# A change to a kernel

A Trainium2 kernel in Tile. Each change is traced through the code before it is run; then its result is given, and at the end why.

## The reference

~~~python
import jax, jax.numpy as jnp
from jax import lax
import numpy as np
D_MODEL = 1024
BATCH = 1
SEQ = 2048
DEPTH = 1
CHUNK = 64
Q_BLOCK = 128
EPS = 1e-6
SB_HEADS = 8
SB_HEAD_DIM = 64
SB_WIDTH = SB_HEADS * SB_HEAD_DIM
MLA_HEADS = 8
MLA_NOPE_DIM = 64
MLA_ROPE_DIM = 32
MLA_V_DIM = 64
MLA_Q_LORA = 384
MLA_KV_LORA = 256
MLA_QK_DIM = MLA_NOPE_DIM + MLA_ROPE_DIM
MLA_WIDTH = MLA_HEADS * MLA_V_DIM
ROPE_THETA = 10000.0
N_BRANCH = 2
IN_SPLIT_SIZES = (SB_WIDTH, SB_WIDTH, SB_WIDTH, SB_WIDTH,
                  MLA_Q_LORA, MLA_KV_LORA, MLA_ROPE_DIM, MLA_WIDTH,
                  N_BRANCH * D_MODEL)
IN_COLS = sum(IN_SPLIT_SIZES)
kernel_name = "hybrid_stickbreaking_mla_gated_block"
def rmsnorm(x, g):
    x32 = x.astype(jnp.float32)
    inv = lax.rsqrt(jnp.mean(x32 * x32, axis=-1, keepdims=True) + EPS)
    return (x32 * inv).astype(x.dtype) * g
def rope_tables(seq_len):
    half = MLA_ROPE_DIM // 2
    inv_freq = ROPE_THETA ** (-jnp.arange(half, dtype=jnp.float32) / half)
    ang = jnp.arange(seq_len, dtype=jnp.float32)[:, None] * inv_freq[None, :]
    return jnp.cos(ang), jnp.sin(ang)
def apply_rope(x, cos, sin):
    half = x.shape[-1] // 2
    x32 = x.astype(jnp.float32)
    x1, x2 = x32[..., :half], x32[..., half:]
    c, s = cos[None, :, None, :], sin[None, :, None, :]
    return jnp.concatenate([x1 * c - x2 * s, x1 * s + x2 * c], axis=-1).astype(x.dtype)
def to_query_blocks(q):
    b, s, h, d = q.shape
    return q.reshape(b, s // Q_BLOCK, Q_BLOCK, h, d).transpose(1, 0, 3, 2, 4)
def from_query_blocks(o):
    nb, b, h, qb, d = o.shape
    return o.transpose(1, 0, 3, 2, 4).reshape(b, nb * qb, h, d)
def stick_breaking_attention(q, k, v):
    seq_len = q.shape[1]
    scale = q.shape[-1] ** -0.5
    key_pos = jnp.arange(seq_len)
    qb = to_query_blocks(q)
    def block(args):
        q_blk, i = args
        q_pos = i * Q_BLOCK + jnp.arange(Q_BLOCK)
        z = jnp.einsum("bhqd,bshd->bhqs", q_blk, k).astype(jnp.float32) * scale
        strict = key_pos[None, :] < q_pos[:, None]
        log_beta = jax.nn.log_sigmoid(z)
        log_1m = jnp.where(strict, jax.nn.log_sigmoid(-z), 0.0)
        later = lax.cumsum(log_1m, axis=3, reverse=True) - log_1m
        w = jnp.where(strict, jnp.exp(log_beta + later), 0.0)
        return jnp.einsum("bhqs,bshd->bhqd", w.astype(v.dtype), v)
    o = lax.map(block, (qb, jnp.arange(qb.shape[0])))
    return from_query_blocks(o)
def chunk_causal_softmax_attention(q, k, v):
    seq_len = q.shape[1]
    scale = q.shape[-1] ** -0.5
    key_chunk = jnp.arange(seq_len) // CHUNK
    qb = to_query_blocks(q)
    def block(args):
        q_blk, i = args
        q_chunk = (i * Q_BLOCK + jnp.arange(Q_BLOCK)) // CHUNK
        allowed = key_chunk[None, :] <= q_chunk[:, None]
        z = jnp.einsum("bhqd,bshd->bhqs", q_blk, k).astype(jnp.float32) * scale
        p = jax.nn.softmax(jnp.where(allowed, z, -jnp.inf), axis=-1)
        return jnp.einsum("bhqs,bshd->bhqd", p.astype(v.dtype), v)
    o = lax.map(block, (qb, jnp.arange(qb.shape[0])))
    return from_query_blocks(o)
def setup_inputs(seed: int = 0) -> dict:
    key = jax.random.key(seed)
    ks = jax.random.split(key, 16)
    f32 = jnp.float32
    def nrm(k, shape, fan_in):
        return jax.random.normal(k, shape, f32) * (fan_in ** -0.5)
    def gain(k, n):
        return 1.0 + 0.01 * jax.random.normal(k, (DEPTH, n), f32)
    return {
        "x": jax.random.normal(ks[0], (BATCH, SEQ, D_MODEL), f32),
        "norm_in_g": gain(ks[1], D_MODEL),
        "w_in": nrm(ks[2], (DEPTH, D_MODEL, IN_COLS), D_MODEL),
        "b_gate": 0.1 * jax.random.normal(ks[3], (DEPTH, N_BRANCH * D_MODEL), f32),
        "q_norm_g": gain(ks[4], MLA_Q_LORA),
        "w_q_up": nrm(ks[5], (DEPTH, MLA_Q_LORA, MLA_HEADS * MLA_QK_DIM), MLA_Q_LORA),
        "kv_norm_g": gain(ks[6], MLA_KV_LORA),
        "w_kv_up": nrm(ks[7], (DEPTH, MLA_KV_LORA, MLA_HEADS * (MLA_NOPE_DIM + MLA_V_DIM)), MLA_KV_LORA),
        "w_o_sb": nrm(ks[8], (DEPTH, SB_WIDTH, D_MODEL), SB_WIDTH),
        "w_o_mla": nrm(ks[9], (DEPTH, MLA_WIDTH, D_MODEL), MLA_WIDTH),
        "w_out": nrm(ks[10], (DEPTH, D_MODEL, D_MODEL), D_MODEL),
        "norm_f_g": 1.0 + 0.01 * jax.random.normal(ks[11], (D_MODEL,), f32),
    }
def reference(x, norm_in_g, w_in, b_gate, q_norm_g, w_q_up, kv_norm_g, w_kv_up,
              w_o_sb, w_o_mla, w_out, norm_f_g):
    b, s, _ = x.shape
    cos, sin = rope_tables(s)
    offsets = [int(o) for o in np.cumsum(IN_SPLIT_SIZES)[:-1]]
    for l in range(DEPTH):
        h = rmsnorm(x, norm_in_g[l])
        proj = jnp.einsum("bsd,de->bse", h, w_in[l])
        (q_sb, k_sb, v_sb, gate_sb, c_q, c_kv, k_rope,
         gate_mla, gate_logits) = jnp.split(proj, offsets, axis=-1)
        o_sb = stick_breaking_attention(
            q_sb.reshape(b, s, SB_HEADS, SB_HEAD_DIM),
            k_sb.reshape(b, s, SB_HEADS, SB_HEAD_DIM),
            v_sb.reshape(b, s, SB_HEADS, SB_HEAD_DIM)).reshape(b, s, SB_WIDTH)
        y_sb = jnp.einsum("bsc,cd->bsd", o_sb * jax.nn.silu(gate_sb), w_o_sb[l])
        q = jnp.einsum("bsr,re->bse", rmsnorm(c_q, q_norm_g[l]), w_q_up[l])
        q = q.reshape(b, s, MLA_HEADS, MLA_QK_DIM)
        q_nope, q_rope = q[..., :MLA_NOPE_DIM], q[..., MLA_NOPE_DIM:]
        q_rope = apply_rope(q_rope, cos, sin)
        kv = jnp.einsum("bsr,re->bse", rmsnorm(c_kv, kv_norm_g[l]), w_kv_up[l])
        kv = kv.reshape(b, s, MLA_HEADS, MLA_NOPE_DIM + MLA_V_DIM)
        k_nope, v_mla = kv[..., :MLA_NOPE_DIM], kv[..., MLA_NOPE_DIM:]
        k_rope = apply_rope(k_rope[:, :, None, :], cos, sin)
        q_full = jnp.concatenate([q_nope, q_rope], axis=-1)
        k_full = jnp.concatenate(
            [k_nope, jnp.broadcast_to(k_rope, (b, s, MLA_HEADS, MLA_ROPE_DIM))], axis=-1)
        o_mla = chunk_causal_softmax_attention(q_full, k_full, v_mla).reshape(b, s, MLA_WIDTH)
        y_mla = jnp.einsum("bsc,cd->bsd", o_mla * jax.nn.silu(gate_mla), w_o_mla[l])
        g = jax.nn.sigmoid(gate_logits + b_gate[l]).reshape(b, s, N_BRANCH, D_MODEL)
        merged = g[:, :, 0, :] * y_sb + g[:, :, 1, :] * y_mla
        x = x + jnp.einsum("bsd,de->bse", merged, w_out[l])
    return rmsnorm(x, norm_f_g)
_drawn_inputs = setup_inputs
def setup_inputs(seed=0):
    import zlib
    import numpy as np
    out = dict(_drawn_inputs(seed))
    spreads = {}
    factors = {'norm_in_g': 8.0, 'b_gate': 7.292, 'q_norm_g': 8.0, 'kv_norm_g': 8.0, 'norm_f_g': 5.653}
    for name, (base, spread) in spreads.items():
        noise = np.random.default_rng([zlib.crc32(name.encode()), seed]).standard_normal(out[name].shape)
        drawn = base * np.exp(spread * noise) if base else spread * noise
        out[name] = __import__('jax').numpy.asarray(drawn.astype(out[name].dtype))
    for name, factor in factors.items():
        out[name] = (out[name] * factor).astype(out[name].dtype)
    return out
~~~

## The kernel

This version passes the check below. Parts that the changes do not touch are left out, as marked.

~~~python
from contextlib import ExitStack
import numpy as np
import concourse.bass as bass
import concourse.tile as tile
from concourse import mybir
F32 = mybir.dt.float32
F16 = mybir.dt.float16
AF = mybir.ActivationFunctionType
ALU = mybir.AluOpType
AX = mybir.AxisListType
P = 128
S = 2048
D = 1024
NB = S // P
KD = D // P
H = 8
WB = 384
EPS = 1e-6
HS = 2.0 ** 10
WS = 2.0 ** 14
PS = 2.0 ** 14
QS = 2.0 ** -20
TINY = 1e-30
NEG = -3.0e38
PLAN = [17] * 8 + [8] * 7 + [4]
SCALES = ("g", 5)
EARLY = 4
LEAD = 7
FIRST = 0
def block_kernel(tc, x, norm_in_g, w_in, w_ck, b_gate, q_norm_g, w_q_up, kv_norm_g, w_kv_up,
                 w_o_sb, w_o_mla, w_out, norm_f_g, rope, out):
    nc = tc.nc
    V, A, G, T, SP = nc.vector, nc.scalar, nc.gpsimd, nc.tensor, nc.sync
    with ExitStack() as ctx:
        const = ctx.enter_context(tc.tile_pool(name="const", bufs=1))
        big = ctx.enter_context(tc.tile_pool(name="big", bufs=1))
        fctx = ctx.enter_context(ExitStack())
        wfp = fctx.enter_context(tc.tile_pool(name="wfp", bufs=2, side="right"))
        wctx = fctx.enter_context(ExitStack())
        wst = wctx.enter_context(tc.tile_pool(name="wst", bufs=2, side="right"))
        sm = ctx.enter_context(tc.tile_pool(name="sm", bufs=6))
        dram = ctx.enter_context(tc.tile_pool(name="dram", bufs=1, space=bass.MemoryType.DRAM))
        qk_d = [dram.tile([P, 4, NB, 128], F16, name=f"qkd{b}") for b in range(H // 2)]
        v_d = [dram.tile([P, 2, NB, 128], F16, name=f"vd{b}") for b in range(H // 2)]
        mq_d = [dram.tile([P, 4, NB, 2, 128], F16, name=f"mqd{g}") for g in range(2)]
        mk_d = dram.tile([P, NB, H + 1, 128], F16, name="mkd")
        mv_d = dram.tile([P, NB, H, 128], F16, name="mvd")
        o_d = dram.tile([P, NB, 1024], F32, name="od")
        g_d = [dram.tile([P, 3072], F32, name=f"gd{i}") for i in range(NB)]
        g_in = const.tile([P, KD], F32, name="g_in")
        g_q = const.tile([P, 3], F32, name="g_q")
        g_kv = const.tile([P, 2], F32, name="g_kv")
        rp = const.tile([P, NB, 64], F32, name="rp")
        mhalf = const.tile([P, 1], F32, name="mhalf")
# ... lines 55 to 58 left out
        def largest_square(g, n, name):
            a = const.tile([P, 1], F32, name=name)
            t = const.tile([P, n], F32, name=name + "t")
            V.tensor_tensor(out=t, in0=g, in1=g, op=ALU.mult)
            V.tensor_reduce(out=a, in_=t, axis=AX.X, op=ALU.max)
            return a
# ... lines 65 to 67 left out
        wjunk = const.tile([P, 1024], mybir.dt.bfloat16, name="wjunk")
        def inv_rms(ssq, c1, c0, f):
            V.tensor_scalar(out=f, in0=ssq, scalar1=c1, scalar2=c0, op0=ALU.mult, op1=ALU.add)
            G.tensor_tensor(out=f, in0=f, in1=mhalf, op=ALU.pow)
        def bound_of(ss, g2, m, rm):
            V.tensor_reduce(out=m, in_=ss, axis=AX.X, op=ALU.add)
            if g2 is not None:
                V.tensor_tensor(out=m, in0=m, in1=g2, op=ALU.mult)
            G.partition_all_reduce(m, m, P, bass.bass_isa.ReduceOp.max)
            V.tensor_scalar(out=m, in0=m, scalar1=TINY, scalar2=None, op0=ALU.max)
            G.tensor_tensor(out=rm, in0=m, in1=mhalf, op=ALU.pow)
            V.tensor_tensor(out=m, in0=m, in1=rm, op=ALU.mult)
        def weight_tiles(kk, n):
            t = wst.tile([P, 3072], F32, name="w", tag="w")
            return [t[:, 1536 * a:1536 * (a + 1)].bitcast(F16)[:, 0:kk * n].rearrange("p (k c) -> p k c", c=n) for a in range(2)]
        def prep_w(src, kk, n, g, g2, name):
            m = const.tile([P, 1], F32, name=f"m_{name}")
            am = sm.tile([P, KD], F32, name="am", tag="am")
            kh = 4 if kk == 8 else kk
            st = []
            for k0 in range(0, kk, kh):
                s = wfp.tile([P, 4 * WB], F32, name="wf", tag="wf")[:, 0:kh * n].rearrange("p (k c) -> p k c", c=n)
                SP.dma_start(out=s, in_=src[:, k0:k0 + kh, :])
                for k in range(0, kh, 2):
                    A.activation(out=wjunk[:, 0:2 * n], in_=s[:, k:k + 2, :].rearrange("p k c -> p (k c)"), func=AF.Square,
                                 accum_out=am[:, (k0 + k) // 2:(k0 + k) // 2 + 1])
                st.append(s)
            gs = sm.tile([P, KD], F32, name="gs", tag="gs")
            rm = sm.tile([P, 1], F32, name="rm", tag="rm")
            bound_of(am[:, 0:kk // 2], g2, m, rm)
            V.tensor_scalar(out=gs[:, 0:kk], in0=g, scalar1=rm, scalar2=WS, op0=ALU.mult, op1=ALU.mult)
            hi, lo = weight_tiles(kk, n)
            for k in range(kk):
                s = st[k // kh][:, k % kh, :]
                A.activation(out=hi[:, k, :], in_=s, func=AF.Copy, scale=gs[:, k:k + 1])
                V.scalar_tensor_tensor(out=lo[:, k, :], in0=s, scalar=gs[:, k:k + 1], in1=hi[:, k, :],
                                       op0=ALU.mult, op1=ALU.subtract)
            return hi, lo, m
        def split(src, scale, hi, lo):
            A.activation(out=hi, in_=src, func=AF.Copy, scale=scale)
            V.scalar_tensor_tensor(out=lo, in0=src, scalar=scale, in1=hi, op0=ALU.mult, op1=ALU.subtract)
        def gemm(ps, xh, xl, wh, wl, kk, first=True, last=True):
            for k in range(kk):
                T.matmul(out=ps, lhsT=xh(k), rhs=wh(k), start=(k == 0), stop=False)
                T.matmul(out=ps, lhsT=xh(k), rhs=wl(k), start=False, stop=False)
                T.matmul(out=ps, lhsT=xl(k), rhs=wh(k), start=False, stop=(k == kk - 1))
        tps = []
        with ExitStack() as tctx:
            actx = tctx.enter_context(ExitStack())
            pctx = tctx.enter_context(ExitStack())
            pmm = pctx.enter_context(tc.tile_pool(name="pmm", bufs=2, space=bass.MemoryType.PSUM, side="right"))
            psum = actx.enter_context(tc.tile_pool(name="psum", bufs=2, space=bass.MemoryType.PSUM))
            un = actx.enter_context(tc.tile_pool(name="un", bufs=3))
            kvp = actx.enter_context(tc.tile_pool(name="kvp", bufs=3))
            one = actx.enter_context(tc.tile_pool(name="one", bufs=1))
            rctx = wctx.enter_context(ExitStack())
            mctx = wctx.enter_context(ExitStack())
            rows = rctx.enter_context(tc.tile_pool(name="rows", bufs=2, side="right"))
            more = []
            count = [0]
            def ps_mm():
                return pmm.tile([P, 512], F32, name="mm", tag="mm")
            def ps_z():
                return psum.tile([P, 1024], F32, name="z", tag="z")
            def ps_av():
                return psum.tile([P, 512], F32, name="av", tag="av")
            hT = [big.tile([P, 2 * KD, S // 2], F16, name=f"hT{a}", tag=f"big{a}") for a in range(2)]
            junk = rows.tile([P, WB], mybir.dt.bfloat16, name="junk", bufs=1)
            def u_tile():
                return un.tile([P, 1032], F32, name="U", tag="U")
            def b_tile():
                return un.tile([P, 1032], F32, name="B", tag="B")
            def hl_tile(n):
                count[0] += 1
                pool, bufs = (more[0], 3) if more and count[0] % 5 % 2 == 0 else (un, 2)
                return pool.tile([P, 2048], F16, name="hl", tag="hl", bufs=bufs)[:, 0:2 * n]
            def hlT_tile():
                pool, bufs = (more[0], 3) if more and count[0] % 5 % 2 == 0 else (un, 2)
                return pool.tile([P, 16, 128], F16, name="hlT", tag="hlT", bufs=bufs)
            def norm_x(i):
                xt = (b_tile() if i % 2 else u_tile())[:, 0:1024]
                SP.dma_start(out=xt, in_=x[i * P:(i + 1) * P, :])
                hl = (hlT_tile().rearrange("p a c -> p (a c)") if i % 2 else hl_tile(1024))
                ssq = sm.tile([P, 1], F32, name="ssq", tag="ssq")
                f = sm.tile([P, 1], F32, name="f", tag="f")
                A.activation(out=hl[:, 0:1024], in_=xt, func=AF.Square, accum_out=ssq)
                inv_rms(ssq, HS ** -2 / D, EPS * HS ** -2, f)
                split(xt, f, hl[:, 0:1024], hl[:, 1024:2048])
                SP.dma_start_transpose(out=hT[i // 8][:, :, i % 8 * P:(i % 8 + 1) * P], in_=hl)
            def proj(ps, i, wh, wl):
                hi = hT[i // 8][:, :, i % 8 * P:(i % 8 + 1) * P]
                gemm(ps, lambda k: hi[:, k, :], lambda k: hi[:, KD + k, :],
                     lambda k: wh[:, k, :], lambda k: wl[:, k, :], KD)
            def sb_prep(hp):
                wh, wl, m = prep_w(w_in[hp], KD, WB, g_in, g2_in, f"sb{hp}")
                zc = const.tile([P, 1], F32, name=f"zc{hp}")
                nzc = const.tile([P, 1], F32, name=f"nzc{hp}")
                of = const.tile([P, 1], F32, name=f"of{hp}")
                V.tensor_scalar(out=zc, in0=m, scalar1=m, scalar2=2.0 ** -11, op0=ALU.mult, op1=ALU.mult)
                V.tensor_scalar(out=nzc, in0=zc, scalar1=-1.0, scalar2=None, op0=ALU.mult)
                V.tensor_scalar(out=of, in0=m, scalar1=2.0 ** -4 / PS, scalar2=None, op0=ALU.mult)
                return wh, wl, zc, nzc, of
            def sb_project(hp, pre):
                wh, wl = pre[0:2]
                for i in range(NB):
                    ps = ps_mm()[:, 0:WB]
                    proj(ps, i, wh, wl)
                    if i % 2 == 0:
                        r = rows.tile([P, 1536], F16, name="r", tag="r", bufs=3)
                    rv = r.rearrange("p (a i l c) -> p a i l c", a=6, i=2, l=2)
                    split(ps.rearrange("p (a c) -> p a c", a=6), QS, rv[:, :, i % 2, 0, :], rv[:, :, i % 2, 1, :])
                    if i % 2:
                        rt = rows.tile([P, 9, 128], F16, name="rt", tag="rt", bufs=3)
# ... lines 181 to 186 left out
            def av_chunk(av, hl, vt, blk0, n, first, last):
                nb = n // P
                t = hlT_tile()
                SP.dma_start_transpose(out=t[:, 0:2 * nb, :], in_=hl)
                for j in range(nb):
                    v = vt[blk0 // 8][:, blk0 % 8 + j, :]
                    T.matmul(out=av[:, 0:64], lhsT=t[:, j, :], rhs=v[:, 0:64],
                             start=(first and j == 0), stop=False)
                    T.matmul(out=av[:, 0:64], lhsT=t[:, j, :], rhs=v[:, 64:128], start=False, stop=False)
                    T.matmul(out=av[:, 0:64], lhsT=t[:, nb + j, :], rhs=v[:, 0:64],
                             start=False, stop=(last and j == nb - 1))
            def o_group(col):
                cur = {}
                def put(av, f, i):
                    if i % 4 == 0:
                        cur["t"] = kvp.tile([P, 4, 64], F32, name="ot", tag="ot", bufs=2)
                    o = cur["t"][:, i % 4, :]
                    A.activation(out=o, in_=av[:, 0:64], func=AF.Copy, scale=f)
                    if i % 4 == 3:
                        (A if col == 960 else SP).dma_start(out=o_d[:, i - 3:i + 1, col:col + 64], in_=cur["t"])
                return put
            def kv_tiles(ks, vs):
                kt, vt = [], []
                for src, dst, nm in ((ks, kt, "kt"), (vs, vt, "vt")):
                    for a in range(2):
                        t = kvp.tile([P, 8, 128], F16, name=nm, tag=nm, bufs=3)
                        SP.dma_start(out=t, in_=src[:, 8 * a:8 * a + 8, :])
                        dst.append(t)
                return kt, vt
            def chunks(i):
                L = S - i * P
                return [(0, L)] if i >= 8 else [(0, L - 1024), (L - 1024, 1024)]
            def scores(z, kt, stats, b0, n, extra=None):
                subs = [(s, min(512, n - s)) for s in range(0, n, 512)]
                mats = [(st, kt) for st in stats] + ([extra] if extra else [])
                for a, (st, mv) in enumerate(mats):
                    half, o = mv[b0 // 8], b0 % 8
                    for s, c in subs:
                        T.matmul(out=z[:, s:s + c], lhsT=st,
                                 rhs=half[:, o + s // P:o + (s + c) // P, :].rearrange("p a b -> p (a b)"),
                                 start=(a == 0), stop=(a == len(mats) - 1))
            def load_q(src, q, swapped):
                G.dma_start(out=q, in_=src)
                G.dma_start(out=swapped[0:64], in_=src[64:128])
                G.dma_start(out=swapped[64:128], in_=src[0:64])
            def sb_units(h, pre):
                zc, nzc, of = pre[2:5]
                kt, vt = kv_tiles(qk_d[h // 2][:, h % 2], v_d[h // 2][:, h % 2])
                put = o_group(h * 64)
                for i in range(NB):
                    if i % 4 == 0:
                        qt4 = kvp.tile([P, 3, 4, 128], F16, name="qt", tag="qt", bufs=2)
                        load_q(qk_d[h // 2][:, 2 + h % 2, i:i + 4], qt4[:, 0], qt4[:, 1])
                    av = ps_av()
                    prev = None
                    cks = chunks(i)
                    for ci, (c0, n) in enumerate(cks):
                        z = ps_z()
                        scores(z, kt, [qt4[:, 0, i % 4, :], qt4[:, 1, i % 4, :]], i + c0 // P, n)
                        U, B = u_tile(), b_tile()
                        A.activation(out=U[:, 1:n + 1], in_=z[:, 0:n], func=AF.Sigmoid, scale=nzc)
                        A.activation(out=B[:, 0:n], in_=z[:, 0:n], func=AF.Sigmoid, scale=zc)
                        if ci == 0:
                            G.affine_select(out=U[:, 1:129], in_=U[:, 1:129], pattern=[[1, 128]], base=0,
                                            channel_multiplier=-1, compare_op=ALU.is_gt, fill=1.0)
                            G.affine_select(out=B[:, 0:128], in_=B[:, 0:128], pattern=[[1, 128]], base=0,
                                            channel_multiplier=-1, compare_op=ALU.is_gt, fill=0.0)
                            G.memset(U[:, 0:1], PS)
                        else:
                            V.tensor_copy(out=U[:, 0:1], in_=prev)
                        V.tensor_tensor_scan(out=U[:, 1:n + 1], data0=U[:, 1:n + 1], data1=U[:, 1:n + 1],
                                             initial=U[:, 0:1], op0=ALU.mult, op1=ALU.bypass)
                        prev = U[:, n:n + 1]
                        V.tensor_tensor(out=B[:, 0:n], in0=B[:, 0:n], in1=U[:, 0:n], op=ALU.mult)
                        hl = hl_tile(n)
                        hi, lo = hl[:, 0:n], hl[:, n:2 * n]
                        A.copy(out=hi, in_=B[:, 0:n])
                        V.tensor_tensor(out=lo, in0=B[:, 0:n], in1=hi, op=ALU.subtract)
                        av_chunk(av, hl, vt, i + c0 // P, n, ci == 0, ci == len(cks) - 1)
                    put(av, of, i)
                    yield
            def normed_ct(i, wh, wl, n, nk, m24, m14, cdim):
                ps = ps_mm()[:, 0:n]
                proj(ps, i, wh, wl)
                ssq = sm.tile([P, 1], F32, name="ssq", tag="ssq")
                f = sm.tile([P, 1], F32, name="f", tag="f")
                A.activation(out=junk[:, 0:cdim], in_=ps[:, 0:cdim], func=AF.Square, scale=m24, accum_out=ssq)
                inv_rms(ssq, 1.0 / cdim, EPS, f)
                V.tensor_tensor(out=f, in0=f, in1=m14, op=ALU.mult)
                c = rows.tile([P, 768], F16, name="c", tag="c")
                split(ps[:, 0:cdim], f, c[:, 0:cdim], c[:, cdim:2 * cdim])
                ct = rows.tile([P, 6, 128], F16, name="ct", tag="ct")
                SP.dma_start_transpose(out=ct[:, 0:2 * nk, :], in_=c[:, 0:2 * cdim])
                return ps, ct
            def scaled(m, e, name):
                t = const.tile([P, 1], F32, name=name)
                V.tensor_scalar(out=t, in0=m, scalar1=e, scalar2=None, op0=ALU.mult)
                return t
            def rotate(ps3, i, res):
                a = ps3.shape[1]
                t = sm.tile([P, 4, 32], F32, name="rt1", tag="rt1", bufs=2)[:, 0:a, :]
                c = rp[:, i, 0:32].unsqueeze(1).broadcast_to([P, a, 32])
                s0 = rp[:, i, 32:48].unsqueeze(1).broadcast_to([P, a, 16])
                s1 = rp[:, i, 48:64].unsqueeze(1).broadcast_to([P, a, 16])
                V.tensor_tensor(out=res, in0=ps3, in1=c, op=ALU.mult)
                V.tensor_tensor(out=t[:, :, 0:16], in0=ps3[:, :, 16:32], in1=s0, op=ALU.mult)
                V.tensor_tensor(out=t[:, :, 16:32], in0=ps3[:, :, 0:16], in1=s1, op=ALU.mult)
                V.tensor_tensor(out=res, in0=res, in1=t, op=ALU.add)
            def prep_up(w, kk, n, g, g2, name):
                wv = w.rearrange("(k p) e -> p k e", p=P)
                m = const.tile([P, 1], F32, name=f"m_{name}")
                am = sm.tile([P, KD], F32, name="am", tag="am")
                hn = n // 2
                st = []
                for c in range(2):
                    s = wfp.tile([P, 4 * WB], F32, name="wf", tag="wf")[:, 0:kk * hn].rearrange("p (k c) -> p k c", c=hn)
# ... lines 303 to 307 left out
                gs = sm.tile([P, KD], F32, name="gs", tag="gs")
                rm = sm.tile([P, 1], F32, name="rm", tag="rm")
# ... lines 310 to 316 left out
            def up(ct, nk, uh, ul, hn):
                z = ps_z()
                for c in range(2):
                    gemm(z[:, c * 512:c * 512 + hn], lambda k: ct[:, k, :], lambda k: ct[:, nk + k, :],
                         lambda k: uh[:, k, c * hn:(c + 1) * hn], lambda k: ul[:, k, c * hn:(c + 1) * hn], nk)
                return z
            def mq_prep():
                wh, wl, mcq = prep_w(w_in[4], KD, 384, g_in, g2_in, "cq")
                uh, ul, mq = prep_up(w_q_up, 3, 768, g_q, g2_q, "qu")
                m24, m14 = scaled(mcq, 2.0 ** -24, "cq24"), scaled(mcq, 2.0 ** -14, "cq14")
                return wh, wl, uh, ul, mq, m24, m14
            def mq_project(pre):
# ... lines 329 to 331 left out
                for i in range(NB):
                    ct, nxt = nxt, first(i + 1)
                    z = up(ct, 3, uh, ul, 384)
                    for g in range(2):
                        zg = z[:, g * 512:g * 512 + 384].rearrange("p (h c) -> p h c", h=4)
                        r = rows.tile([P, 1536], F16, name="r", tag="r", bufs=3)
                        rv = r[:, 0:1024].rearrange("p (h c) -> p h c", h=4)
                        split(zg[:, :, 0:64], QS, rv[:, :, 0:64], rv[:, :, 64:128])
                        rr = sm.tile([P, 4, 32], F32, name="rr", tag="rr", bufs=2)
# ... lines 341 to 346 left out
                        rt = rows.tile([P, 9, 128], F16, name="rt", tag="rt", bufs=3)
# ... lines 348 to 351 left out
            def mk_prep(mq):
# ... lines 353 to 355 left out
                mk = const.tile([P, 1], F32, name="mk")
                rmk = const.tile([P, 1], F32, name="rmk")
                fkn = const.tile([P, 1], F32, name="fkn")
                fkr = const.tile([P, 1], F32, name="fkr")
# ... lines 360 to 363 left out
                mzc = const.tile([P, 1], F32, name="mzc")
# ... lines 365 to 368 left out
            def mk_project(pre):
                wh, wl, uh, ul, m24, m14, fkn, fkr = pre[0:8]
                def first(i):
# ... lines 372 to 374 left out
                    r = rows.tile([P, 1536], F16, name="r", tag="r", bufs=3)
                    rr = sm.tile([P, 4, 32], F32, name="rr", tag="rr", bufs=2)
# ... lines 377 to 384 left out
                for i in range(NB):
                    (ct, r), nxt = nxt, first(i + 1)
                    z = up(ct, 2, uh, ul, 512)
                    zv = z.rearrange("p (h a c) -> p h a c", h=8, a=2)
                    rk = r[:, 0:1024].rearrange("p (h l c) -> p h l c", h=8, l=2)
                    split(zv[:, :, 0, :], fkn, rk[:, :, 0, :], rk[:, :, 1, :])
                    rvt = rows.tile([P, 1536], F16, name="r", tag="r", bufs=3)[:, 0:1024].rearrange("p (h l c) -> p h l c", h=8, l=2)
                    split(zv[:, :, 1, :], QS, rvt[:, :, 0, :], rvt[:, :, 1, :])
                    rt = rows.tile([P, 9, 128], F16, name="rt", tag="rt", bufs=3)
# ... lines 394 to 397 left out
            m3 = one.tile([P, NB, 128], F16, name="m3")
            def mla_units(h, pre):
                mzc = pre[8]
                if h == 0:
                    SP.dma_start(out=m3, in_=mk_d[:, :, 8, :])
                kt, vt = kv_tiles(mk_d[:, :, h, :], mv_d[:, :, h, :])
                put = o_group(512 + h * 64)
                for i in range(NB):
                    if i % 4 == 0:
                        qt4 = kvp.tile([P, 3, 4, 128], F16, name="qt", tag="qt", bufs=2)
# ... lines 408 to 412 left out
                    av = ps_av()
                    cks = chunks(i)
                    mx = sm.tile([P, 4], F32, name="mx", tag="mx")
                    ls = sm.tile([P, 2], F32, name="ls", tag="ls")
                    G.memset(mx, NEG)
                    zs = []
                    for ci, (c0, n) in enumerate(cks):
                        z = ps_z()
                        scores(z, kt, [qm[:, i % 4, 0, :], qt4[:, 2, i % 4, :]], i + c0 // P, n,
                               (qm[:, i % 4, 1, :], [m3[:, 0:8, :], m3[:, 8:16, :]]))
                        Z = u_tile() if ci == 0 else b_tile()
                        lo_c = 64 if ci == 0 else 0
                        if ci == 0:
                            G.memset(Z[64:128, 0:64], NEG)
                            V.tensor_scalar(out=Z[0:64, 0:64], in0=z[0:64, 0:64], scalar1=mzc[0:64], scalar2=None,
                                            op0=ALU.mult, op1=ALU.max, accum_out=mx[0:64, 2:3])
                        V.tensor_scalar(out=Z[:, lo_c:n], in0=z[:, lo_c:n], scalar1=mzc, scalar2=None,
                                        op0=ALU.mult, op1=ALU.max, accum_out=mx[:, ci:ci + 1])
                        zs.append(Z)
                    nb = sm.tile([P, 1], F32, name="nb", tag="nb")
                    V.tensor_reduce(out=nb, in_=mx, axis=AX.X, op=ALU.max, negate=True)
                    for ci, (c0, n) in enumerate(cks):
                        Z = zs[ci]
                        A.activation(out=Z[:, 0:n], in_=Z[:, 0:n], func=AF.Exp, bias=nb, accum_out=ls[:, ci:ci + 1])
                        hl = hl_tile(n)
                        hi, lo = hl[:, 0:n], hl[:, n:2 * n]
                        A.activation(out=hi, in_=Z[:, 0:n], func=AF.Copy, scale=PS)
                        V.scalar_tensor_tensor(out=lo, in0=Z[:, 0:n], scalar=PS, in1=hi,
                                               op0=ALU.mult, op1=ALU.subtract)
                        av_chunk(av, hl, vt, i + c0 // P, n, ci == 0, ci == len(cks) - 1)
                    f = sm.tile([P, 1], F32, name="fo", tag="fo")
                    if len(cks) == 2:
                        V.tensor_tensor(out=ls[:, 0:1], in0=ls[:, 0:1], in1=ls[:, 1:2], op=ALU.add)
                    V.reciprocal(out=f, in_=ls[:, 0:1])
                    put(av, f, i)
                    yield
            def gate_prep(b):
                c0 = b * WB
                wh, wl, m = prep_w(w_in[5 + b], KD, WB, g_in, g2_in, f"gt{b}")
                mf = scaled(m, 2.0 ** -24, f"gt24{b}")
                bc = max(0, 1024 - c0)
                bt = None
                if bc < WB:
                    bt = wst.tile([P, WB], F32, name="bt", tag="bt")
                    SP.dma_start(out=bt[:, bc:WB], in_=b_gate[0:1, c0 + bc - 1024:c0 + WB - 1024].broadcast_to([P, WB - bc]))
                return wh, wl, mf, bc, bt, c0
            def gate_project(pre, part):
                wh, wl, mf, bc, bt, c0 = pre
                for i in part:
                    ps = ps_mm()[:, 0:WB]
                    proj(ps, i, wh, wl)
                    go = wst.tile([P, WB], F32, name="go", tag="go", bufs=2)
                    if bc > 0:
                        A.activation(out=go[:, 0:min(bc, WB)], in_=ps[:, 0:min(bc, WB)], func=AF.Copy, scale=mf)
                    if bc < WB:
                        V.scalar_tensor_tensor(out=go[:, bc:WB], in0=ps[:, bc:WB], scalar=mf, in1=bt[:, bc:WB],
                                               op0=ALU.mult, op1=ALU.add)
                    G.dma_start(out=g_d[i][:, c0:c0 + WB], in_=go)
                    yield
            pre = {}
            prepare = {
                "sb": sb_prep, "mq": lambda b: mq_prep(), "mk": lambda b: mk_prep(pre["mq", 0][4]), "g": gate_prep}
            project = {
                "sb": sb_project, "mq": lambda b, p: mq_project(p), "mk": lambda b, p: mk_project(p),
# ... lines 477 to 480 left out
            def prep(j):
                if j < len(steps):
                    kind, b = steps[j]
                    kind = kind[0:1] if kind[0] == "g" else kind
                    if (kind, b) not in pre:
                        pre[kind, b] = prepare[kind](b)
            def tail_scale(ws, name):
                m = const.tile([P, 1], F32, name=f"m_{name}")
                am = const.tile([P, 8], F32, name=f"am_{name}")
                V.memset(am, 0.0)
                j = 0
                for w in ws:
                    wv = w.rearrange("(k p) e -> p k e", p=P)
                    for k in range(wv.shape[1]):
                        s = wfp.tile([P, 4 * WB], F32, name="wf", tag="wf")[:, 0:1024]
# ... lines 496 to 498 left out
                r = const.tile([P, 1], F32, name=f"r_{name}")
# ... lines 500 to 502 left out
            def resident(j, ws):
                t = big.tile([P, 16, 1024], F16, name=f"WHL{j}", tag=f"big{j}")
                k0 = 0
                for w, r in ws:
                    wv = w.rearrange("(k p) e -> p k e", p=P)
                    for k in range(wv.shape[1]):
                        s = wfp.tile([P, 4 * WB], F32, name="wf", tag="wf")[:, 0:1024]
                        SP.dma_start(out=s, in_=wv[:, k, :])
                        split(s, r, t[:, k0, :], t[:, 8 + k0, :])
                        k0 += 1
                return t[:, 0:8, :], t[:, 8:16, :]
            W = {}
            def scales():
                mow = const.tile([P, 1], F32, name="mow")
                m_o, r_o = tail_scale([w_o_sb, w_o_mla], "wo")
                m_w, r_w = tail_scale([w_out], "wout")
                V.tensor_scalar(out=mow, in0=m_o, scalar1=m_w, scalar2=2.0 ** -56, op0=ALU.mult, op1=ALU.mult)
                W["s"] = r_o, r_w, mow
            def dense_stream():
                prep(0)
                for j, (kind, b) in enumerate(steps):
# ... lines 524 to 528 left out
                    if kind == "mk":
                        rctx.close()
                        more.append(mctx.enter_context(tc.tile_pool(name="more", bufs=3, side="right", reuse_waits="tile")))
# ... lines 532 to 536 left out
            def ps_y():
                return tps[0].tile([P, 512], F32, name="y")
            def ps_yo():
                return tps[1].tile([P, 512], F32, name="yo")
            tl = []
            def token_split(u, hl, ut, name):
                am = sm.tile([P, 1], F32, name=f"am{name}", tag=f"am{name}")
                r = sm.tile([P, 1], F32, name=f"r{name}", tag=f"r{name}")
                V.tensor_reduce(out=am, in_=u, axis=AX.X, op=ALU.max, apply_absolute_value=True)
                V.tensor_scalar(out=am, in0=am, scalar1=TINY, scalar2=None, op0=ALU.max)
                V.reciprocal(out=r, in_=am)
                V.tensor_scalar(out=r, in0=r, scalar1=PS, scalar2=None, op0=ALU.mult)
                split(u, r, hl[:, 0:1024], hl[:, 1024:2048])
                SP.dma_start_transpose(out=ut, in_=hl)
                return am
            ahead = {}
            def gated(i):
                if i % 3 == 1:
                    g = wst.tile([P, 3072], F32, name="w", tag="w")
                    b = wst.tile([P, 3072], F32, name="w", tag="w")
                    ot = b[:, 0:1024]
                    hl, ut = b[:, 1024:2048].bitcast(F16), b[:, 2048:3072].bitcast(F16).rearrange("p (a c) -> p a c", c=128)
                else:
                    tp = tl[i % 3 // 2]
                    g = tp.tile([P, 3072], F32, name="gt", bufs=1)
                    ot = tp.tile([P, 1024], F32, name="ot2", bufs=1)
                    hl = tp.tile([P, 2048], F16, name="hla", bufs=1)
                    ut = tp.tile([P, 16, 128], F16, name="uta", bufs=1)
                ga, gl = g[:, 0:1024], g[:, 1024:3072]
                if i < 2:
                    SP.dma_start(out=g, in_=g_d[i])
                    SP.dma_start(out=ot, in_=o_d[:, i, :])
                else:
                    SP.dma_start(out=ga, in_=g_d[i][:, 0:1024])
                    SP.dma_start(out=ot, in_=o_d[:, i, :])
                    SP.dma_start(out=gl, in_=g_d[i][:, 1024:3072])
                V.tensor_tensor(out=ot[:, 0:512], in0=ot[:, 0:512], in1=ga[:, 0:512], op=ALU.mult)
                V.scalar_tensor_tensor(out=ot[:, 512:1024], in0=ot[:, 512:1024], scalar=pre["mk", 0][9], in1=ga[:, 512:1024],
                                       op0=ALU.mult, op1=ALU.mult)
                A.activation(out=g if i < 2 else ga, in_=g if i < 2 else ga, func=AF.Sigmoid)
                V.tensor_tensor(out=ot, in0=ot, in1=ga, op=ALU.mult)
                am = token_split(ot, hl, ut, "a")
                if i >= 2:
                    A.activation(out=gl, in_=gl, func=AF.Sigmoid)
                ahead[i] = [gl, ut, am]
            def merge(i):
# ... lines 583 to 593 left out
                hl = tl[1].tile([P, 2048], F16, name="hlb", bufs=2)
                mt = tl[1].tile([P, 16, 128], F16, name="utb", bufs=2)
                ahead[i] += [mt, token_split(mg, hl, mt, "b")]
            def finish(i):
                if "gf" not in W:
                    W["gf"] = tl[-1].tile([P, D], F32, name="gf", bufs=1)
                    SP.dma_start(out=W["gf"], in_=norm_f_g.broadcast_to([P, D]))
                gl, ut, am1, mt, am2 = ahead.pop(i)
                xo = tl[-1].tile([P, 1024], F32, name="xt", bufs=3)
                SP.dma_start(out=xo, in_=x[i * P:(i + 1) * P, :])
                f = sm.tile([P, 1], F32, name="fy", tag="fy")
                V.tensor_scalar(out=f, in0=am2, scalar1=am1, scalar2=W["s"][2], op0=ALU.mult, op1=ALU.mult)
                for n in range(2):
                    ps = ps_yo()
                    gemm(ps, lambda k: mt[:, k, :], lambda k: mt[:, 8 + k, :],
                         lambda k: W["w"][0][:, k, n * 512:(n + 1) * 512],
                         lambda k: W["w"][1][:, k, n * 512:(n + 1) * 512], 8)
                    V.scalar_tensor_tensor(out=xo[:, n * 512:(n + 1) * 512], in0=ps, scalar=f,
                                           in1=xo[:, n * 512:(n + 1) * 512], op0=ALU.mult, op1=ALU.add)
                ssq = sm.tile([P, 1], F32, name="ssq", tag="ssq")
                fi = sm.tile([P, 1], F32, name="f", tag="f")
                A.activation(out=wjunk, in_=xo, func=AF.Square, accum_out=ssq)
                inv_rms(ssq, 1.0 / D, EPS, fi)
                V.scalar_tensor_tensor(out=xo, in0=xo, scalar=fi, in1=W["gf"], op0=ALU.mult, op1=ALU.mult)
                SP.dma_start(out=out[i * P:(i + 1) * P, :], in_=xo)
            def advance(n):
                for _ in range(n):
                    next(ds, None)
            for i in range(LEAD):
                norm_x(i)
# ... lines 624 to 630 left out
            for h in range(2 * H):
                if h == 2 * H - 1:
                    mctx.close()
                    more.clear()
                    tl.append(tctx.enter_context(tc.tile_pool(name="tl0", bufs=1, side="right", reuse_waits="tile")))
                it = sb_units(h, pre["sb", h // 2]) if h < H else mla_units(h - H, pre["mk", 0])
                tot = sum(S - i * P for i in range(NB))
                cum, done = 0, 0
                for i, _ in enumerate(it):
                    cum += S - i * P
                    want = PLAN[h] * cum // tot
                    advance(want - done)
                    done = want
                    if h == 2 * H - 1 and i == EARLY:
                        gated(0)
            advance(10 ** 6)
            gated(1)
            actx.close()
            tl.append(tctx.enter_context(tc.tile_pool(name="tl", bufs=2, reuse_waits="tile")))
            tps.append(tctx.enter_context(tc.tile_pool(name="tpy", bufs=6, space=bass.MemoryType.PSUM, reuse_waits="tile")))
# ... lines 651 to 653 left out
            tps.append(tctx.enter_context(tc.tile_pool(name="tpo", bufs=2, space=bass.MemoryType.PSUM, side="right", reuse_waits="tile")))
# ... lines 655 to 660 left out
def _rope_rows():
    half = 16
    inv = (np.float32(10000.0) ** (-np.arange(half, dtype=np.float32) / np.float32(half))).astype(np.float32)
    ang = np.arange(S, dtype=np.float32)[:, None] * inv[None, :]
    c, s = np.cos(ang), np.sin(ang)
    t = np.concatenate([c, c, -s, s], axis=1).astype(np.float32) * np.float32(QS)
    return np.ascontiguousarray(t[::-1].reshape(NB, P, 64).transpose(1, 0, 2))
def kernel(x, norm_in_g, w_in, b_gate, q_norm_g, w_q_up, kv_norm_g, w_kv_up,
           w_o_sb, w_o_mla, w_out, norm_f_g):
    import concourse.bacc as _bacc
    from concourse.bass_utils import run_bass_kernel_spmd as _run
    def cols(g):
        return np.ascontiguousarray(np.asarray(g).reshape(-1, P).T)
    def rowblock(a):
        return a.reshape(KD, P, -1).transpose(1, 0, 2)
# ... lines 676 to 680 left out
    ins = [
        ("x", np.ascontiguousarray(np.asarray(x)[0, ::-1])),
        ("norm_in_g", cols(norm_in_g)),
        ("w_in", np.stack([rowblock(w[:, c]) for c in blocks])),
        ("w_ck", rowblock(w[:, 2432:2720])),
        ("b_gate", np.asarray(b_gate)),
# ... lines 687 to 698 left out
    for name, a in ins:
        a = np.ascontiguousarray(a)
        arrays[f"in_{name}_dram"] = a
        args.append(nc.dram_tensor(f"in_{name}_dram", a.shape, mybir.dt.from_np(a.dtype), kind="ExternalInput").ap())
    args.append(nc.dram_tensor("out_0_dram", (S, D), F32, kind="ExternalOutput").ap())
# ... lines 704 to 709 left out
~~~

## The check

Each version is built for the chip and then run in the instruction-level simulator with its race detector on. The run must end, and the outputs must be finite and agree with the reference within bounds. A version can fail by a data race, a semaphore race, a deadlock, NaN or inf, wrong values, a read of memory that it has not written, or a refusal by the build. The simulator fills memory that was never written with NaN and refuses most reads of bytes that still belong to an earlier tile. Tile gives a tile its slot at its first write; tiles of one tag take their slots in the order in which the code first writes them, while other ready work may be reordered; a deadlock over slots is found when the kernel is built.

## Change 1, to the kernel above

~~~diff
--- before.py
+++ after.py
@@ -1,3 +1,4 @@
+from collections import deque
 from contextlib import ExitStack
 import numpy as np
 import concourse.bass as bass
@@ -24,7 +25,7 @@
 NEG = -3.0e38
 PLAN = [17] * 8 + [8] * 7 + [4]
 SCALES = ("g", 5)
-EARLY = 4
+EARLY = 6
 LEAD = 7
 FIRST = 0
 def block_kernel(tc, x, norm_in_g, w_in, w_ck, b_gate, q_norm_g, w_q_up, kv_norm_g, w_kv_up,
@@ -110,7 +111,8 @@
             for k in range(kk):
                 T.matmul(out=ps, lhsT=xh(k), rhs=wh(k), start=(k == 0), stop=False)
                 T.matmul(out=ps, lhsT=xh(k), rhs=wl(k), start=False, stop=False)
-                T.matmul(out=ps, lhsT=xl(k), rhs=wh(k), start=False, stop=(k == kk - 1))
+                last_pe[0] = T.matmul(out=ps, lhsT=xl(k), rhs=wh(k), start=False, stop=(k == kk - 1))
+        last_pe = [None]
         tps = []
         with ExitStack() as tctx:
             actx = tctx.enter_context(ExitStack())
@@ -184,17 +186,35 @@
                         G.dma_start(out=v_d[hp][:, :, i - 1:i + 1].rearrange("p a i c -> p a (i c)"),
                                      in_=r[:, 0:512].rearrange("p (a n) -> p a n", a=2))
                     yield
-            def av_chunk(av, hl, vt, blk0, n, first, last):
+            second, third = deque(), deque()
+            def run_third(keep):
+                while len(third) > keep:
+                    third.popleft()()
+            def run_second(keep):
+                while len(second) > keep:
+                    second.popleft()()
+            def weigh(unit, vt, blk0, n, first, last, fill, done):
+                run_third(2 if more else 1)
+                hl = hl_tile(n)
+                fill(hl[:, 0:n], hl[:, n:2 * n])
                 nb = n // P
                 t = hlT_tile()
                 SP.dma_start_transpose(out=t[:, 0:2 * nb, :], in_=hl)
-                for j in range(nb):
-                    v = vt[blk0 // 8][:, blk0 % 8 + j, :]
-                    T.matmul(out=av[:, 0:64], lhsT=t[:, j, :], rhs=v[:, 0:64],
-                             start=(first and j == 0), stop=False)
-                    T.matmul(out=av[:, 0:64], lhsT=t[:, j, :], rhs=v[:, 64:128], start=False, stop=False)
-                    T.matmul(out=av[:, 0:64], lhsT=t[:, nb + j, :], rhs=v[:, 0:64],
-                             start=False, stop=(last and j == nb - 1))
+                def values():
+                    if first:
+                        unit["av"] = ps_av()
+                    av = unit["av"]
+                    with tc.issue_after(last_pe[0].ins):
+                        for j in range(nb):
+                            v = vt[blk0 // 8][:, blk0 % 8 + j, :]
+                            T.matmul(out=av[:, 0:64], lhsT=t[:, j, :], rhs=v[:, 0:64],
+                                     start=(first and j == 0), stop=False)
+                            T.matmul(out=av[:, 0:64], lhsT=t[:, j, :], rhs=v[:, 64:128], start=False, stop=False)
+                            T.matmul(out=av[:, 0:64], lhsT=t[:, nb + j, :], rhs=v[:, 0:64],
+                                     start=False, stop=(last and j == nb - 1))
+                    if last:
+                        done(av)
+                third.append(values)
             def o_group(col):
                 cur = {}
                 def put(av, f, i):
@@ -222,7 +242,7 @@
                 for a, (st, mv) in enumerate(mats):
                     half, o = mv[b0 // 8], b0 % 8
                     for s, c in subs:
-                        T.matmul(out=z[:, s:s + c], lhsT=st,
+                        last_pe[0] = T.matmul(out=z[:, s:s + c], lhsT=st,
                                  rhs=half[:, o + s // P:o + (s + c) // P, :].rearrange("p a b -> p (a b)"),
                                  start=(a == 0), stop=(a == len(mats) - 1))
             def load_q(src, q, swapped):
@@ -237,8 +257,7 @@
                     if i % 4 == 0:
                         qt4 = kvp.tile([P, 3, 4, 128], F16, name="qt", tag="qt", bufs=2)
                         load_q(qk_d[h // 2][:, 2 + h % 2, i:i + 4], qt4[:, 0], qt4[:, 1])
-                    av = ps_av()
-                    prev = None
+                    unit = {}
                     cks = chunks(i)
                     for ci, (c0, n) in enumerate(cks):
                         z = ps_z()
@@ -252,18 +271,19 @@
                             G.affine_select(out=B[:, 0:128], in_=B[:, 0:128], pattern=[[1, 128]], base=0,
                                             channel_multiplier=-1, compare_op=ALU.is_gt, fill=0.0)
                             G.memset(U[:, 0:1], PS)
-                        else:
-                            V.tensor_copy(out=U[:, 0:1], in_=prev)
-                        V.tensor_tensor_scan(out=U[:, 1:n + 1], data0=U[:, 1:n + 1], data1=U[:, 1:n + 1],
-                                             initial=U[:, 0:1], op0=ALU.mult, op1=ALU.bypass)
-                        prev = U[:, n:n + 1]
-                        V.tensor_tensor(out=B[:, 0:n], in0=B[:, 0:n], in1=U[:, 0:n], op=ALU.mult)
-                        hl = hl_tile(n)
-                        hi, lo = hl[:, 0:n], hl[:, n:2 * n]
-                        A.copy(out=hi, in_=B[:, 0:n])
-                        V.tensor_tensor(out=lo, in0=B[:, 0:n], in1=hi, op=ALU.subtract)
-                        av_chunk(av, hl, vt, i + c0 // P, n, ci == 0, ci == len(cks) - 1)
-                    put(av, of, i)
+                        def stick(U=U, B=B, n=n, ci=ci, c0=c0, i=i, unit=unit, last=(ci == len(cks) - 1)):
+                            if ci > 0:
+                                V.tensor_copy(out=U[:, 0:1], in_=unit["prev"])
+                            V.tensor_tensor_scan(out=U[:, 1:n + 1], data0=U[:, 1:n + 1], data1=U[:, 1:n + 1],
+                                                 initial=U[:, 0:1], op0=ALU.mult, op1=ALU.bypass)
+                            unit["prev"] = U[:, n:n + 1]
+                            V.tensor_tensor(out=B[:, 0:n], in0=B[:, 0:n], in1=U[:, 0:n], op=ALU.mult)
+                            def fill(hi, lo):
+                                A.copy(out=hi, in_=B[:, 0:n])
+                                V.tensor_tensor(out=lo, in0=B[:, 0:n], in1=hi, op=ALU.subtract)
+                            weigh(unit, vt, i + c0 // P, n, ci == 0, last, fill, lambda av: put(av, of, i))
+                        second.append(stick)
+                        run_second(1)
                     yield
             def normed_ct(i, wh, wl, n, nk, m24, m14, cdim):
                 ps = ps_mm()[:, 0:n]
@@ -410,7 +430,7 @@
                         G.dma_start(out=qm.rearrange("p i a c -> p (i a c)"), in_=src.rearrange("p i a c -> p (i a c)"))
                         G.dma_start(out=qt4[0:64, 2], in_=src[64:128, :, 0, :])
                         G.dma_start(out=qt4[64:128, 2], in_=src[0:64, :, 0, :])
-                    av = ps_av()
+                    unit = {}
                     cks = chunks(i)
                     mx = sm.tile([P, 4], F32, name="mx", tag="mx")
                     ls = sm.tile([P, 2], F32, name="ls", tag="ls")
@@ -431,20 +451,22 @@
                         zs.append(Z)
                     nb = sm.tile([P, 1], F32, name="nb", tag="nb")
                     V.tensor_reduce(out=nb, in_=mx, axis=AX.X, op=ALU.max, negate=True)
-                    for ci, (c0, n) in enumerate(cks):
-                        Z = zs[ci]
-                        A.activation(out=Z[:, 0:n], in_=Z[:, 0:n], func=AF.Exp, bias=nb, accum_out=ls[:, ci:ci + 1])
-                        hl = hl_tile(n)
-                        hi, lo = hl[:, 0:n], hl[:, n:2 * n]
-                        A.activation(out=hi, in_=Z[:, 0:n], func=AF.Copy, scale=PS)
-                        V.scalar_tensor_tensor(out=lo, in0=Z[:, 0:n], scalar=PS, in1=hi,
-                                               op0=ALU.mult, op1=ALU.subtract)
-                        av_chunk(av, hl, vt, i + c0 // P, n, ci == 0, ci == len(cks) - 1)
-                    f = sm.tile([P, 1], F32, name="fo", tag="fo")
-                    if len(cks) == 2:
-                        V.tensor_tensor(out=ls[:, 0:1], in0=ls[:, 0:1], in1=ls[:, 1:2], op=ALU.add)
-                    V.reciprocal(out=f, in_=ls[:, 0:1])
-                    put(av, f, i)
+                    def softmax(cks=cks, zs=zs, ls=ls, nb=nb, unit=unit, i=i):
+                        f = sm.tile([P, 1], F32, name="fo", tag="fo")
+                        for ci, (c0, n) in enumerate(cks):
+                            Z = zs[ci]
+                            A.activation(out=Z[:, 0:n], in_=Z[:, 0:n], func=AF.Exp, bias=nb, accum_out=ls[:, ci:ci + 1])
+                            def fill(hi, lo, Z=Z, n=n):
+                                A.activation(out=hi, in_=Z[:, 0:n], func=AF.Copy, scale=PS)
+                                V.scalar_tensor_tensor(out=lo, in0=Z[:, 0:n], scalar=PS, in1=hi,
+                                                       op0=ALU.mult, op1=ALU.subtract)
+                            weigh(unit, vt, i + c0 // P, n, ci == 0, ci == len(cks) - 1, fill,
+                                  lambda av: put(av, f, i))
+                        if len(cks) == 2:
+                            V.tensor_tensor(out=ls[:, 0:1], in0=ls[:, 0:1], in1=ls[:, 1:2], op=ALU.add)
+                        V.reciprocal(out=f, in_=ls[:, 0:1])
+                    second.append(softmax)
+                    run_second(1)
                     yield
             def gate_prep(b):
                 c0 = b * WB
@@ -630,6 +652,8 @@
                     norm_x(i + LEAD)
             for h in range(2 * H):
                 if h == 2 * H - 1:
+                    run_second(0)
+                    run_third(0)
                     mctx.close()
                     more.clear()
                     tl.append(tctx.enter_context(tc.tile_pool(name="tl0", bufs=1, side="right", reuse_waits="tile")))
@@ -643,6 +667,8 @@
                     done = want
                     if h == 2 * H - 1 and i == EARLY:
                         gated(0)
+            run_second(0)
+            run_third(0)
             advance(10 ** 6)
             gated(1)
             actx.close()
~~~

### Trace

1. Hunks, in order.
- An import of `deque`.
- `EARLY` goes from 4 to 6, so `gated(0)` moves from unit 4 to unit 6 of the last head. It reads `g_d[0]` and `o_d[:, 0, :]`.
- `gemm` and `scores` store their latest matmul in `last_pe[0]`.
- `av_chunk` becomes `weigh`. It makes `hl`, `t` and the transpose at once and queues the value matmuls in `third`. Tags are `hl`, `hlT`, `av`.
- `sb_units`: scan, multiply and `weigh` move into `stick`, queued in `second`. Tags are `U`, `B`.
- `mla_units`: exp and `weigh` move into `softmax`, queued in `second`. Tags are `ls`, `nb`, `fo`, `U`, `B`.
- Both queues are drained before `mctx.close()` and again before `advance(10 ** 6)`.

2. Names and closures. `last_pe = [None]` is assigned before any call of `gemm`. `values` runs only after some `scores` call, so `last_pe[0]` holds a matmul. `stick` binds `U, B, n, ci, c0, i, unit, last` as defaults. Its `fill` and lambda read these locals, and that call is over before another starts. `softmax` binds `cks, zs, ls, nb, unit, i`, and its `fill` binds `Z, n`. `vt`, `put` and `of` belong to one generator call and are not rebound there. A unit left over from head h therefore still uses head h's `vt` and `put`.

3. Is `f` read before it is written in `softmax`? `weigh` for the last chunk calls `run_third` first and appends `values` afterwards, so this unit's `done` cannot run inside that `weigh`. The `V.reciprocal(out=f, ...)` line comes before any later `run_third`. For unit 0, third = [(0,0),(0,1)] when `softmax` ends, with `f` already written. The order holds.

4. `U` and `B`, three slots each. In iteration c the code writes U_c and B_c, appends stick c and runs stick c-1, which may read `unit["prev"]` = U_{c-2}. U_{c+1} then takes U_{c-2}'s slot, whose last reader has been emitted. First trips: chunk 0 is held; chunk 1 runs stick 0; chunk 2 runs stick 1 and no tile is evicted; chunk 3 takes slot 0, last read by stick 1. B_{c-2} was last read by `fill` in stick c-2. For MLA a unit takes one U and at most one B, with a lag of one unit, so at most two are live. The move from head 7 to head 8 leaves one stick in `second`, run at MLA unit 0. Three slots are enough.

5. `prev` order. Stick 1 of a unit copies U_0's last element after stick 0 has scanned it, because the deque is first in, first out. A unit with one chunk starts from `G.memset(U[:, 0:1], PS)`, emitted before its stick. The values are as before.

6. `hlT` slots without `more`. keep = 1: `run_third(1)` leaves one pending t, then a new t is made, so two are live in two slots. `hl` is released by its transpose, emitted in the same `weigh`. This fits.

7. `hlT` slots with `more`. keep = 2, so three are live. The pool follows `count[0] % 5 % 2`: residues 0, 2, 4 use `more` (3 slots) and 1, 3 use `un` (2 slots). Any three consecutive counts hold at most two of either pool. This fits as well.

8. What happens at the moment `more` appears? Let `third` = [k-1, k], both t tiles in `un`. The next `weigh` keeps both and, if its residue is 1 or 3, its t wants a third `un` slot while the matmuls of k-1 are emitted only later. Is that a cycle? Those matmuls come at `weigh` k+2 in iteration k+3, behind `last_pe` = scores k+3. Scores k+3 need z_{k+1} released by the sigmoids into U_{k+1} and B_{k+1}. B_{k+1} needs B_{k-2}, read by a fill already able to finish. None of these needs t(k+1). The `av` slot is released by puts of earlier units, which also do not need it. The first write of t(k+1) waits while other ready work moves past it, so the slot comes free. The lines that fix the exact switch point are left out, but the dependency graph has no cycle for either residue.

9. Can `issue_after` close a cycle elsewhere? values(j) waits behind scores emitted in iteration j+3 or j+4. Those scores need `z` slots, hence sigmoids, hence B slots, hence fills of chunks five back, hence `hl` and `hlT` slots whose readers were emitted earlier. Each link points backwards in code order. Both sides are TensorE, whose matmuls start and complete in program order by the Trainium skill's TensorE page, so the edge needs no wait. The form `last_pe[0].ins` cannot be checked from printed lines.

10. PSUM. `mm` takes 2 banks, `z` 2 x 2, `av` 2, in all 8, unchanged. `av` is created in `values` of the first chunk and filled by that unit's chunks in deque order. Only the very first matmul has `start`, so the zero region is cleared once per unit, as the Trainium skill's PSUM page asks. Score matmuls between the chunks go to other banks. `done(av)` is emitted after the last group's matmul.

11. `vt`, three slots, two per head. Head h+1's second half takes the slot of head h's `vt[0]`. At head end the pending chunks belong to units 14 and 15, all in `vt[1]`. Chunks split at block 8, so `vt[0]` is last read at i = 7 and those matmuls are long emitted. Head h+1's first half takes head h-1's `vt[1]`. That closes.

12. Small tiles. `ls` and `nb` live about two units and `fo` up to a few chunks, against `bufs=6`. `ot` has two slots and puts arrive in unit order.

13. Does `gated(0)` read `o_d` before it is written? Column 960 for blocks 0 to 3 is sent at put 3. In the last head `more` is empty, so keep = 1. At i = 4 softmax 3 has run but (3,0),(3,1) are still in `third`; the old `EARLY` would have read unwritten DRAM. At i = 6 softmax 5 has run: `third` holds (5,0),(5,1), so puts 0 to 4 are emitted. The group-of-four DMA precedes `gated(0)` in code, and the tracked DRAM tile orders the read. `g_d[0]` is only read later than before.

14. Pool closes. `run_second(0); run_third(0)` stand before `mctx.close()`, while `more` is still non-empty, so no deferred reader of that pool remains. The second drain precedes `actx.close()`, covering `un`, `kvp` and `psum`, and also `gated(1)`, whose `o_d` block 1 is complete. `cur["t"]` for units 12 to 15 is sent by put 15 in that drain.

15. Operands: every engine call is the earlier one moved, with the same dtypes and memories.

16. Weighing. No fault follows from the printed lines. The riskiest access is `gated(0)`'s read of `o_d[:, 0, :]`, closed by `EARLY = 6` together with `run_third(2 if more else 1)`. Next is the slot switch of step 8, closed by the lack of any path from t(k+1) to the matmuls of k-1. The remaining doubt is the builder's handling of the `issue_after` edges. The forecast is a pass.

Verdict before the run: it passes the check (chance of passing: 80 in 100).

### Result

The version passed the check. It also gave the right result on a Trainium2 chip.

## Why change 1 passed

A near version produced NaN or inf:

~~~text
NonfiniteError: od_84 has 8192 nan elements, 6.25%
~~~

From that version to this one:

~~~diff
--- before.py
+++ after.py
@@ -26,5 +26,5 @@
 PLAN = [17] * 8 + [8] * 7 + [4]
 SCALES = ("g", 5)
-EARLY = 4
+EARLY = 6
 LEAD = 7
 FIRST = 0
~~~

The easiest place to break is `gated(0)`. It loads `o_d[:, 0, :]` in the last head, while that head's columns 960 to 1023 leave through a put that is now deferred. `put` sends blocks 0 to 3 only at `i % 4 == 3`, and only from `done(av)` inside `values`.

In that head `more` is empty, so `run_third` keeps one entry. After unit 4 the code has run softmax 3, but `third` still holds both chunks of unit 3. Put 3, and the DMA with it, has not been emitted. Tile orders a read only behind writes that the code has already made, so a later write gives the read nothing to wait on.

With `EARLY = 6`, softmax 5 has run and puts 0 to 4 are emitted. The DMA then precedes the read in code, and the tracked tile orders the two.

The near version, with `EARLY = 4`, reports 8192 NaN elements, 6.25% of 131072. That total is 128 x 1024, the size of one block of `o_d`, and 8192 is 128 x 64, one head's columns. The name `od_84` fits the tile `od`; that the columns are 960 to 1023 is likely, since the message gives no columns. The original kernel could use 4 because it called `put` within unit 3 itself. The rule is from the code and the simulator's NaN fill.

The trace in hindsight. The forecast was right. Step 13 decided it, and it predicted the near version's failure; its counts recompute correctly.

Step 11 is false: "the pending chunks belong to units 14 and 15". In a stick-breaking head `second` holds unit 15, and `third` holds 13 and 14 at keep 1, or 12 to 14 at keep 2. All are in `vt[1]`, so the closure stands. Step 3's list for unit 0, `[(0,0),(0,1)]`, is exact only in the last head: in the MLA heads before it keep is 2, and the previous head's last chunk stands in front. The order of `f` is unaffected.

Step 8 rested on the left-out switch point of `more`, and step 9 on the builder's handling of `issue_after`. Step 9's chain counts one chunk per iteration, which fits every stick-breaking unit, since `run_second(1)` stands inside the chunk loop there, and not two-chunk MLA units. The pass settles that the build finds no slot deadlock and accepts `last_pe[0].ins`.

To carry over. When a change defers a producer's final write through queues, count the entries still pending at each early consumer placed by a fixed index, and check that the write is emitted in code before that read.
